# A change to a kernel

A Trainium2 kernel in raw Bass. Each change is traced through the code before it is run; then its result is given, and at the end why.

## The inputs

From the reference program:

~~~python
D_MODEL = 1024
BATCH = 1
SEQ = 256
DEPTH = 1
CHUNK = 64
EPS = 1e-6
A_HEADS = 8
A_DK = 128
A_DV = 128
A_QK = A_HEADS * A_DK
A_V = A_HEADS * A_DV
CONV_W = 4
CONV_CH = 2 * A_QK + A_V
B_HEADS = 8
B_DK = 128
B_DV = 128
B_K = B_HEADS * B_DK
B_V = B_HEADS * B_DV
IN_SPLITS = (A_QK, A_QK, A_V, A_HEADS, A_HEADS, A_V, B_K, B_V, B_K, B_V, D_MODEL, D_MODEL)
IN_WIDTH = 3 * A_QK + 2 * A_V + 2 * A_HEADS + 2 * B_K + 2 * B_V + 2 * D_MODEL
N_KEYS = 128
N_EXPERTS = N_KEYS * N_KEYS
P_HEADS = 8
P_DKEY = 256
P_DHALF = P_DKEY // 2
P_TOPK = 16
P_TOKEN_BLOCK = 128
DEPTH_2 = 2
N_MIXERS = 2
N_POOL_LAYERS = (DEPTH_2 + 1) // 2
N_ATTN_LAYERS = DEPTH_2 // 2
ALPHA = (2.0 * DEPTH_2) ** 0.25
BETA = (8.0 * DEPTH_2) ** -0.25
LN_EPS = 1e-5
POOL_WINDOWS = (2, 4, 8, 16)
N_GROUPS = len(POOL_WINDOWS)
GROUP_W = D_MODEL // N_GROUPS
HEAD_DIM = 64
N_HEADS = D_MODEL // (2 * HEAD_DIM)
V_DIM = 2 * HEAD_DIM
D_ATTN = N_HEADS * V_DIM
Q_BLOCK = 128
NUM_BUCKETS = 32
def setup_inputs(seed=0):
    out = dict(first_inputs(seed))
    for name, value in second_inputs(seed + 1).items():
        if name != "x":
            out[name + "_2"] = value
    return out
def setup_inputs(seed=0):
    import zlib
    import numpy as np
    out = dict(_drawn_inputs(seed))
    spreads = {}
    factors = {'a_onorm': 3.794,
     'b_lower_bound': 4.545,
     'b_onorm': 3.921,
     'final_norm': 2.739,
     'pool_scale_2': 8.0,
     'subln_g_2': 8.0}
    for name, (base, spread) in spreads.items():
        noise = np.random.default_rng([zlib.crc32(name.encode()), seed]).standard_normal(out[name].shape)
        drawn = base * np.exp(spread * noise) if base else spread * noise
        out[name] = jnp.asarray(drawn.astype(out[name].dtype))
    for name, factor in factors.items():
        out[name] = (out[name] * factor).astype(out[name].dtype)
    return out
~~~

## The kernel

This version passes the check below. Parts that the changes do not touch are left out, as marked.

~~~python
from contextlib import ExitStack
import numpy as np
import concourse.bass as bass
from concourse import mybir
F32 = mybir.dt.float32
I32 = mybir.dt.int32
U32 = mybir.dt.uint32
ALU = mybir.AluOpType
ACT = mybir.ActivationFunctionType
AX_X = mybir.AxisListType.X
P = 128
D = 1024
T = 256
TILES = T // P
KC = D // P
HEADS = 8
DH = 128
EPS = 1e-6
CONV_W = 4
N_KEYS = 128
TOPK = 16
# ... lines 22 to 35 left out
EARLIER, LATER = slice(0, P // 2), slice(P // 2, P)
BLOCK = P // 2
PANEL = 4096
HALF = 512
# ... lines 40 to 48 left out
PLAN = [("conv", _n["conv"])]
# ... lines 50 to 55 left out
def first_of(plan):
    first, total = {}, 0
# ... lines 58 to 62 left out
IN_WALL, WALL_PANELS = first_of(WEIGHTS)
COUNT = dict(PLAN)
WALL_AT = [IN_WALL[x.split(".")[0]] + q + (x == "qk") for x, n in PLAN for q in range(n)]
HALF_AT = {}
for _name, _n in PLAN:
    HALF_AT[_name] = sum(n for x, n in PLAN if FIRST[x] < FIRST[_name]
                         and not x.startswith("down") and "." not in x)
# ... lines 70 to 95 left out
def pool_matrices():
    s, t = np.meshgrid(np.arange(T), np.arange(T), indexing="ij")
    groups = [((s <= t) & (s > t - w)) / np.minimum(t + 1, w) - (s == t) for w in WINDOWS]
    m = np.stack(groups, 1).astype(np.float32)
    return np.ascontiguousarray(m.reshape(TILES, P, len(WINDOWS), T).transpose(1, 0, 2, 3))
# ... lines 101 to 104 left out
GATE_A, Q_A, K_A, V_A, F_B, I_B, Q_B, GATE_B, MIX_A, MIX_B = range(PARTS)
SCRATCH = TILES * PARTS * D
STATE_A, STATE_B, KEPT_IN = 12, 13, 14
KEPT = SCRATCH + D * KEPT_IN
NORM_G, NORM_B = SCRATCH + 10 * D, SCRATCH + 11 * D
LOW_0, LOW_1 = KEPT, SCRATCH + D * STATE_B
POOL_AT = SCRATCH
H2, DIAGS = MIX_A, MIX_B
A_LOG, IOTA, MINUS_HALF = 256, 720, 744
ROW_STATS, GAIN, FIRST_STATS = 480, 472, 112
ONCE = ("first_square", "first_variance", "first_scale", "scale_spread", "scales_kept", "minus_half", "bt", "zeros", "exp_a", "z_abs", "ln", "beta", "low_diff", "q_dec", "kb", "k_dec", "q_dec_b", "k_dec_b", "low", "lam_sums", "lam_exp")
DOWN_PRODUCTS = 6
PER_TILE = {"neg_top": 2, "N_l": LEVELS - 1, "both": 2 * LEVELS, "sum_read": 2, "a_kept": 2, "p": 2 * HEADS,
            "best_less_max": 5, "gate_exp": 5, "experts_named": 5, "gates_made": 5, "down_product": DOWN_PRODUCTS}
class Signal:
    def __init__(self, ctx, nc, name):
        self.sem = ctx.enter_context(nc.semaphore(name))
        self.base = 0
    def count(self, n):
        return self.sem, self.base + n
class Chain:
    def __init__(self, ctx, nc, name):
        self.sem = ctx.enter_context(nc.semaphore(name))
        self.n, self.turn = 0, 0
    def next(self):
        self.n += 1
        return self.sem
    def made(self, behind=0):
        return self.sem, self.turn + (self.n - behind)
# ... lines 134 to 151 left out
class Core:
    def __init__(self, nc, ctx, dram):
        self.nc, self.dram = nc, dram
        self.sb = lambda name, shape, dt=F32: ctx.enter_context(nc.sbuf_tensor(name, shape, dt))
        self.panels = self.sb("panels", [P, 2, PANEL])
# ... lines 157 to 160 left out
        self.xT = self.sb("xT", [P, KC, T])
# ... lines 162 to 164 left out
        self.ps = ctx.enter_context(nc.psum_tensor("ps", [P, 8, HALF], F32))
        sig = lambda name: Signal(ctx, nc, name)
        self.panel_loaded = [sig("panel_loaded0"), sig("panel_loaded1")]
        self.half_done = sig("half_done")
        self.panel_done = sig("panel_done")
        self.bank_read = [sig(f"bank_read{b}") for b in range(4)]
        self.bank_uses = [1] * 4
# ... lines 172 to 176 left out
        self.loaded, self.consts_loaded = sig("loaded"), sig("consts_loaded")
# ... lines 178 to 196 left out
        self.dve_chain = Chain(ctx, nc, "dve_chain")
        self.w_bt = self.sb("w_bt", [P, KC, 16])
        self.w_conv = self.sb("w_conv", [P, 3 * HEADS, CONV_W])
        self.bt = self.sb("bt", [P, 32])
# ... lines 201 to 205 left out
    def up(self, name):
        self.risen[name] = self.risen.get(name, 0) + 1
        return self.flag(name)
    def at(self, name, m=0, n=1):
        return self.flag(name), PER_TILE.get(name, 1) * m + n
    def mat(self, name):
        return self.mats[:, MAT[name], :]
    def area(self, at, *shape):
        n = int(np.prod(shape))
        v = self.main[:, at:at + n]
        if len(shape) == 2:
            return v.rearrange("p (a b) -> p a b", a=shape[0])
        if len(shape) == 3:
            return v.rearrange("p (a b c) -> p a b c", a=shape[0], b=shape[1])
        return v
# ... lines 221 to 224 left out
    def stream(self, sp, name, less=0, ahead=None):
        first, n = FIRST[name] + 2, min(COUNT[name], N_PANELS - FIRST[name] - 2) - less
        wall = self.dram["wall"]
        at = WALL_AT[first:first + max(n, 0)]
        if n // 2 > 1 and at == list(range(at[0], at[0] + n)) and not name.startswith("down"):
            pair = wall[at[0]:at[0] + n // 2 * 2].rearrange("(g s) p n -> g s p n", s=2)
            with sp.Fori(0, n // 2) as i:
                for par in range(2):
                    slot = (first + par) % 2
                    sp.wait_ge(self.panel_done.sem, 2 * i + (first + par - 1))
                    sp.dma_start(self.panels[:, slot, :], pair[i, par])\
                      .then_inc(self.panel_loaded[slot].sem, 16)
            loaded = n // 2 * 2
        else:
            loaded = 0
        for q in range(loaded, n):
            slot = (first + q) % 2
            sp.wait_ge(self.panel_done.sem, first + q - 1)
            used = PANEL if not name.startswith("down") or q != DOWN_PANELS - 3 else (FF_T - 4 * (DOWN_PANELS - 1)) * D
            sp.dma_start(self.panels[:, slot, 0:used], wall[at[q]][:, 0:used]).then_inc(self.panel_loaded[slot].sem, 16)
            if ahead == q:
                sp.dma_start(self.area(D * QK_FIRST, PANEL), wall[IN_WALL["qk"]]).then_inc(self.first_qk_loaded.sem, 16)
# ... lines 247 to 262 left out
        slot = (first + par) % 2
        pe.wait_ge(self.panel_loaded[slot].sem, 16 * i + 16 * ((first + par) // 2 + 1))
        return slot
    def panel_of(self, pe, name, q):
        return self.wait_panel(pe, name, q // 2, q % 2)
# ... lines 268 to 282 left out
    def read_beside(self, act, m, n):
        name, q, j = BESIDE[m][n]
        bank = 2 * ((FIRST[name] + q) % 2)
# ... lines 286 to 288 left out
        else:
            done = self.half_done if j == 0 else self.panel_done
            bank += j
            act.wait_ge(done.sem, (HALF_AT[name] if j == 0 else FIRST[name]) + q + 1)
        if x == "b_q":
            ins = act.activation(self.part(m, Q_B)[:, 4 * q:4 * q + 4, :],
                                 self.ps[:, bank, :].rearrange("p (k t) -> p k t", k=4), ACT.Silu)
        else:
# ... lines 297 to 301 left out
            ins = act.activation(self.row(j, at)[:, q * HALF:(q + 1) * HALF], self.ps[:, bank, :], func)
        ins.then_inc(self.bank_read[bank].sem, 1)
    def product_of_tile(self, pe, name, q, actT, channel_major):
        slot = self.wait_panel(pe, name, q // 2, q % 2)
        w = self.panels[:, slot, :].rearrange("p (k n) -> p k n", k=KC)
        bank = 2 * slot
        pe.wait_ge(self.bank_read[bank].sem, self.bank_uses[bank])
        self.bank_uses[bank] += 1
        if channel_major:
            for t in range(4):
                for k in range(KC):
                    mm = pe.matmul(self.ps[:, bank, t * P:(t + 1) * P], w[:, k, t * P:(t + 1) * P],
                                   actT[:, k, :], start=(k == 0), stop=(k == KC - 1))
        else:
            for k in range(KC):
                mm = pe.matmul(self.ps[:, bank, :], actT[:, k, :], w[:, k, :],
                               start=(k == 0), stop=(k == KC - 1))
        mm.then_inc(self.panel_done.sem, 1)
    def products_of_tile(self, pe, name, actT, channel_major):
        for q in range(COUNT[name]):
            self.product_of_tile(pe, name, q, actT, channel_major)
def turn_tile(c, pe, src):
    for n in (0, 2):
        pe.wait_ge(c.bank_read[n].sem, c.bank_uses[n])
        c.bank_uses[n] += 1
        for k in range(4):
            at = (2 * n + k) * P
            mm = pe.transpose(c.ps[:, n, k * P:(k + 1) * P], src[:, at:at + P], c.mat("ident"))
        mm.then_inc(c.turned.sem, 1)
def read_turned_tile(c, act, dst, nth):
    for n in (0, 2):
        act.wait_ge(*c.turned.count(2 * nth + n // 2 + 1))
        act.activation(dst[:, 2 * n:2 * n + 4, :], c.ps[:, n, :].rearrange("p (k t) -> p k t", k=4),
                       ACT.Copy).then_inc(c.bank_read[n].sem, 1)
def wait_turned_tile_read(c, pe):
    for n in (0, 2):
        pe.wait_ge(c.bank_read[n].sem, c.bank_uses[n])
BT_BEHIND = (2, 3)
class Project:
# ... lines 341 to 347 stand in the diff
        self.squared = c.area(10 * D, TILES, D)
# ... lines 349 to 354 stand in the diff
    sp.dma_start(c.mat("ident"), c.dram["mats"][:, MAT["ident"], :]).then_inc(c.ident_loaded.sem, 16)
    sp.dma_start(Project(c).gain, c.dram["norm1"]).then_inc(c.gain_loaded.sem, 16)
    sp.dma_start(c.panels[:, 0, :], c.dram["wall"][0]).then_inc(c.panel_loaded[0].sem, 16)
    sp.dma_start(c.w_conv[:, :, :], c.dram["w_conv"]).then_inc(c.loaded.sem, 16)
    sp.dma_start(c.panels[:, 1, :], c.dram["wall"][1]).then_inc(c.panel_loaded[1].sem, 16)
    sp.dma_start(c.w_bt[:, :, :], c.dram["w_bt"]).then_inc(c.loaded.sem, 16)
    for dst, src in ((c.mats[:, 1:, :], c.dram["mats"][:, 1:, :]), (c.masks[:, :, :], c.dram["masks"]),
                     (c.blocks[:, :, :], c.dram["blocks"]),
                     (c.onorm[:, :, :], c.dram["onorms"]), (c.small[:, A_LOG:A_LOG + 8], c.dram["a_log"]),
                     (c.small[:, A_LOG + 8:A_LOG + 16], c.dram["dt_bias"]),
                     (c.small[:, IOTA:IOTA + TOPK], c.dram["iota"]),
# ... lines 366 to 372 stand in the diff
    for m in range(TILES):
        pe.wait_ge(*c.x_loaded[m].count(16))
        for k in range(KC):
            if m == 0 and k % 2 == 0:
                pe.wait_ge(c.bank_read[k // 2].sem, c.bank_uses[k // 2])
                c.bank_uses[k // 2] += 1
            mm = pe.transpose(t.turned(c, k)[:, m * P:(m + 1) * P], c.x[:, m, k * P:(k + 1) * P], c.mat("ident"))
            if m == 1 and k % 2:
                mm.then_inc(c.up("x_chunks"), 1)
    pe.wait_ge(*c.at("first_scale"))
    for m in range(TILES):
        mm = pe.matmul(t.scale_rows[:, m * P:(m + 1) * P], t.scale[:, m:m + 1].broadcast_to([P, P]),
# ... lines 385 to 391 stand in the diff
            m = BT_BEHIND.index(q)
            for k in range(KC):
                mm = pe.matmul(t.bt[:, 16 * m:16 * m + 16], c.xT[:, k, m * P:(m + 1) * P],
# ... lines 395 to 400 stand in the diff
    act.activation(x, x, ACT.Silu).then_inc(c.up("silu"), 1)
def project_scalar(c, act):
    t = Project(c)
    for n in range(4):
        act.sem_inc(c.bank_read[n].sem, 1)
    for n in range(2):
        act.sem_inc(c.pair_read[n].sem, 1)
    act.wait_ge(*c.x_loaded[0].count(16))
    act.activation(t.squared[:, 0, :], c.x[:, 0, :], ACT.Square,
                   accum_out=t.squares[:, 0:1]).then_inc(c.up("first_square"), 1)
    act.wait_ge(*c.at("scale_spread"))
# ... lines 412 to 418 stand in the diff
            else:
                act.wait_ge(c.panel_done.sem, FIRST["conv"] + q + 1)
            act.activation(t.raw[:, 4 * q + 2 * j:4 * q + 2 * j + 2, 3:3 + T],
                           c.ps[:, bank, :].rearrange("p (k t) -> p k t", k=2),
                           ACT.Copy).then_inc(c.bank_read[bank].sem, 1)
        if q == 3:
            act.wait_ge(*c.at("bt_done", 0, 2))
            act.activation(c.bt[:, :], t.bt, ACT.Copy).then_inc(c.up("bt"), 1)
        if q in (2, 4):
            convolved(c, act, q // 2 - 1)
    act.wait_ge(*c.consts_loaded.count(16 * 9))
    d = Delta(c, 0)
    act.activation(d.neg_a, d.a_log, ACT.Exp).then_inc(c.up("exp_a"), 1)
    act.wait_ge(*c.at("z_abs"))
    act.activation(d.lnp, d.z_abs, ACT.Exp, scale=-1.0).then_inc(c.act_chain.next(), 1)
    act.wait_ge(*c.act_chain.made())
    act.activation(d.lnp, d.lnp, ACT.Ln, bias=1.0).then_inc(c.up("ln"), 1)
    act.wait_ge(*c.at("conv", 0, 3))
def project_vector(c, dve):
    t = Project(c)
    dve.memset(t.raw[:, :, 0:3], 0.0).then_inc(c.up("zeros"), 1)
    dve.wait_ge(*c.x_loaded[1].count(16))
    dve.scalar_tensor_tensor(out=t.squared[:, 1, :], in0=c.x[:, 1, :], scalar=1.0, in1=c.x[:, 1, :],
                             op0=ALU.mult, op1=ALU.mult, accum_out=t.squares[:, 1:2]).then_inc(c.dve_chain.next(), 1)
    dve.wait_ge(*c.dve_chain.made())
    dve.wait_ge(*c.at("first_square"))
    dve.tensor_scalar(t.variance, t.squares, 1.0 / D, EPS, ALU.mult, ALU.add).then_inc(c.up("first_variance"), 1)
    dve.wait_ge(*c.gain_loaded.count(16))
    dve.wait_ge(*c.at("scales_kept"))
    for k in range(KC):
        if k % 2 == 0:
            dve.wait_ge(*c.at("x_chunks", 0, k // 2 + 1))
        ins = dve.scalar_tensor_tensor(out=c.xT[:, k, :], in0=t.turned(c, k), scalar=t.gain[:, k:k + 1],
                                       in1=t.scales, op0=ALU.mult, op1=ALU.mult).then_inc(c.up("xT_made"), 1)
# ... lines 453 to 463 stand in the diff
                    out = t.main[:, :, HEADS * Q_A + at + k, :]
                    src = t.raw[:, at + k, tap:tap + T].rearrange("p (m t) -> p m t", m=TILES)
                    w = c.w_conv[:, at + k, tap:tap + 1]
                    if tap == 0:
                        ins = dve.tensor_scalar(out, src, w, None, ALU.mult)
                    else:
                        dve.wait_ge(*c.dve_chain.made(behind=1))
                        ins = dve.scalar_tensor_tensor(out=out, in0=src, scalar=w, in1=out,
                                                       op0=ALU.mult, op1=ALU.add)
                    ins.then_inc(c.dve_chain.next(), 1)
        if q % 2:
            dve.wait_ge(*c.dve_chain.made())
            dve.memset(c.small[:, 700:701], 0.0).then_inc(c.up("conv"), 1)
        if q == 4:
            d, bt = Delta(c, 0), c.bt[:, :].rearrange("p (m n) -> p m n", m=TILES)
            dve.wait_ge(*c.consts_loaded.count(16 * 9))
            dve.wait_ge(*c.at("bt"))
            dve.tensor_tensor(d.z, bt[:, :, 8:16], spread(d.dt_bias, TILES), ALU.add).then_inc(c.dve_chain.next(), 1)
            dve.wait_ge(*c.dve_chain.made())
            dve.scalar_tensor_tensor(out=d.z_abs, in0=d.z, scalar=-1.0, in1=d.z,
                                     op0=ALU.mult, op1=ALU.max).then_inc(c.up("z_abs"), 1)
class Units:
    def __init__(self, c, names):
        self.c, self.names = c, list(names)
        self.at = {x: i for i, x in enumerate(self.names)}
        assert len(self.at) == len(self.names)
        self.n = 0
# ... lines 491 to 520 left out
def gated_norm_vector(c, dve, of, m, o, gate, which, stat, squared, floor=None):
    def step(ins):
        ins.then_inc(c.dve_chain.next(), 1)
        dve.wait_ge(*c.dve_chain.made())
    dve.wait_ge(*c.at(f"{of}_squares", m))
    step(dve.tensor_reduce(stat[:, 0:8], squared, AX_X, ALU.add))
    if floor is None:
        ins = dve.tensor_scalar(stat[:, 8:16], stat[:, 0:8], 1.0 / DH, EPS, ALU.mult, ALU.add)
    else:
        ins = dve.scalar_tensor_tensor(out=stat[:, 8:16], in0=stat[:, 0:8], scalar=1.0 / DH, in1=floor,
# ... lines 531 to 554 left out
class Experts:
    def __init__(self, c, ctx):
# ... lines 557 to 561 left out
        sem = lambda name: ctx.enter_context(nc.semaphore(name))
# ... lines 563 to 582 left out
        self.buf_of, self.before, self.turn = [], [], []
# ... lines 584 to 640 left out
    def add(self, dve, r):
# ... lines 642 to 645 left out
        if q == 0:
            dve.wait_ge(self.c.panel_done.sem, FIRST[f"w_pq.{m}"] + COUNT[f"w_pq.{m}"])
            ins = dve.tensor_scalar(y, v, self.weights[:, m, q:q + 1], None, ALU.mult)
        else:
            dve.wait_ge(self.added, self.of_dve(r))
            ins = dve.scalar_tensor_tensor(out=y, in0=v, scalar=self.weights[:, m, q:q + 1], in1=y,
# ... lines 652 to 694 left out
        banks = [1 - m, 3 - m]
# ... lines 696 to 699 left out
        for half, b in enumerate(banks):
# ... lines 701 to 712 left out
        for half in range(2):
# ... lines 714 to 738 left out
        slot = lambda n: c.area(SCRATCH + D * n, HEADS, P)
# ... lines 740 to 743 left out
        half = lambda n, k: c.area(SCRATCH + D * n + HALF * k, HEADS, BLOCK)
        self.N_in, self.N_off, self.X_in, self.Y_in = half(3, 0), half(3, 1), half(5, 0), half(5, 1)
        self.PX_in, self.N_l_in = half(7, 0), half(8, 0)
        self.weighed, self.kb, self.wT, self.o = self.N_l, self.g_run, self.decay, self.X
        self.v_t = self.v_new = self.vT
        self.u = self.X if m else self.v_new
        self.q_dec, self.e_cols, self.k_dec = self.qT, self.PX, self.k_t
        self.S = slot(STATE_A)
        sm = c.small
        self.beta, self.z, self.z_abs, self.lnp, self.g = (
            sm[:, 16 * n:16 * n + 16].rearrange("p (m h) -> p m h", m=TILES) for n in range(5))
# ... lines 755 to 761 left out
def delta_scalar(c, m, act):
# ... lines 763 to 765 left out
    if m == 0:
        bt = c.bt[:, :].rearrange("p (m n) -> p m n", m=TILES)
# ... lines 768 to 818 left out
def delta_vector(c, m, dve):
    t, un = Delta(c, m), c.un
    name = t.un
    def step(ins):
        ins.then_inc(c.dve_chain.next(), 1)
        dve.wait_ge(*c.dve_chain.made())
    if m == 0:
        dve.wait_ge(*c.at("ln"))
        step(dve.scalar_tensor_tensor(out=t.g, in0=t.z, scalar=0.0, in1=t.lnp, op0=ALU.max, op1=ALU.add))
        dve.wait_ge(*c.at("exp_a"))
        step(dve.scalar_tensor_tensor(out=t.g, in0=t.g, scalar=-1.0, in1=spread(t.neg_a, TILES),
                                      op0=ALU.mult, op1=ALU.mult))
# ... lines 831 to 864 left out
        dve.tensor_tensor(t.q_dec, t.qT, t.e_cols, ALU.mult).then_inc(c.up("q_dec"), 1)
    yield "kk"
    for l in range(LEVELS):
# ... lines 868 to 894 left out
        if l == LAST:
            ins = dve.tensor_scalar(t.Y[EARLIER, :, LATER], y[EARLIER, :, LATER], -1.0, None, ALU.mult)
        elif l == LAST - 1:
            dve.tensor_tensor(t.Y[EARLIER, :, EARLIER], t.Y_in[EARLIER], y[EARLIER, :, 0:BLOCK], ALU.subtract)
            ins = dve.tensor_tensor(t.Y[LATER, :, LATER], t.Y_in[LATER], y[LATER, :, 0:BLOCK], ALU.subtract)
        else:
            ins = dve.tensor_tensor(t.Y_in, t.Y_in, y[:, :, 0:BLOCK], ALU.subtract)
# ... lines 902 to 909 left out
                dve.tensor_tensor(t.kb, t.k_t, along(t.e_g[:, 0:8], DH), ALU.mult).then_inc(c.up("kb"), 1)
            else:
                step(dve.tensor_tensor(t.e_end, t.weight, t.e_g[:, 8:16], ALU.mult))
                dve.tensor_tensor(t.k_dec, t.k_t, along(t.e_end, DH), ALU.mult).then_inc(c.up("k_dec"), 1)
# ... lines 914 to 918 left out
        dve.tensor_tensor(t.v_new, t.u, un.view(name("ws")), ALU.subtract).then_inc(un.freed(name("ws")), 1)
# ... lines 920 to 924 left out
def delta_tensor(c, m, pe):
    t, un = Delta(c, m), c.un
    name = t.un
    ones, ident, after = c.mat("ones"), c.mat("ident"), c.mat("after")
# ... lines 929 to 945 left out
        pe.wait_ge(*un.emptied(name(x)))
        for h in range(HEADS):
            mm = pe.transpose(un.view(name(x))[:, h, :], src[:, h, :], ident)
        mm.then_inc(un.filled(), 1)
    if m == 0:
# ... lines 951 to 956 stand in the diff
    pe.wait_ge(*c.at("g_run", m))
    wide("decay", after, t.g_run)
    if m:
        wide("g_cols", ones, t.g_run)
    pe.wait_ge(*un.emptied(name("g_rows")))
    for n, mat in enumerate(("upto", "after")):
        mm = pe.matmul(un.view(name("g_rows"), 2)[:, 0, 8 * n:8 * n + 8], c.mat(mat),
                       t.g[:, m, :], start=True, stop=True)
# ... lines 965 to 1032 left out
class Hgrn:
    def __init__(self, c, m):
        self.gate, self.f, self.v, self.qT = (c.part(m, a) for a in (GATE_B, F_B, I_B, Q_B))
        slot = lambda n: c.area(SCRATCH + D * n, HEADS, P)
        if m == 0:
            self.a_qk, self.k_t, self.log_f = slot(9), slot(10), slot(11)
            self.both, self.kT, self.span = c.part(0, Q_A), c.part(0, K_A), c.part(1, F_B)
        else:
            self.both, self.a_qk, self.log_f, self.k_t, self.kT, self.span = (slot(n) for n in range(6))
        self.a_in = c.area(SCRATCH + D * (STATE_A if m else STATE_B), HEADS, BLOCK)
        self.lb, self.lb1 = c.part(1, I_B), c.part(1, Q_B)
        self.sums = self.o = self.log_f
        self.e_b, self.q_dec, self.k_dec, self.squared = self.span, self.both, self.k_t, self.a_qk
        self.S = slot(STATE_B)
        self.stat = c.small[:, 304 + 32 * m:336 + 32 * m]
        self.un = lambda name: f"hgrn{m}.{name}"
# ... lines 1049 to 1060 left out
    act.activation(t.k_t, t.f, ACT.Copy, scale=-1.0, bias=1.0).then_inc(c.up("k_b"), 1)
# ... lines 1062 to 1105 left out
def hgrn_vector(c, m, dve):
    t, un = Hgrn(c, m), c.un
    name = t.un
    def step(ins):
        ins.then_inc(c.dve_chain.next(), 1)
        dve.wait_ge(*c.dve_chain.made())
# ... lines 1112 to 1129 left out
        dve.tensor_tensor(t.k_dec, t.k_t, t.span, ALU.mult).then_inc(c.up("k_dec_b"), 1)
    yield "same"
    halves = lambda x, l: x.rearrange("p h (b s t) -> p (h b) s t", s=2, t=1 << l)
    for stop in hgrn_steps(m):
# ... lines 1134 to 1154 left out
        elif stop.startswith("pick"):
            dve.wait_ge(*un.full(name(f"a{l}")))
            dve.wait_ge(*un.read_out(name(f"a{l - 1}" if l else "same")))
            if l == LAST:
                ins = dve.tensor_copy(t.a_qk[EARLIER, :, LATER], un.view(name(f"a{l}"))[EARLIER, :, LATER])
            else:
                ins = dve.copy_predicated(out=t.a_in, mask=spread(c.masks[:, l, :], HEADS),
# ... lines 1162 to 1166 left out
        dve.tensor_tensor(t.q_dec, t.qT, t.e_b, ALU.mult).then_inc(c.up("q_dec_b"), 1)
# ... lines 1168 to 1190 left out
        mm = pe.transpose(un.view(name("k_t"))[:, h, :], t.k_t[:, h, :], c.mat("ident"))
# ... lines 1192 to 1241 left out
        slot = lambda n, *shape: c.area(base + D * n, *shape)
# ... lines 1243 to 1248 left out
        at = lambda n, *shape: c.area(base + 512 * n, *shape)
# ... lines 1250 to 1260 left out
        self.iota, self.total = c.small[:, IOTA:IOTA + TOPK], c.small[:, 408 + 8 * m:416 + 8 * m]
# ... lines 1262 to 1298 left out
    def project(j, half=None):
        name, bank = t.pq, 2 * ((FIRST[t.pq] + j) % 2)
# ... lines 1301 to 1320 left out
        bank, uses = pq_at[first // 2]
# ... lines 1322 to 1369 left out
    def project(j, half=None):
        bank = 2 * ((FIRST[t.pq] + j) % 2)
# ... lines 1372 to 1409 left out
    def step(ins):
        ins.then_inc(chain.next(), 1)
        dve.wait_ge(*chain.made())
# ... lines 1413 to 1429 left out
        bank = 2 * ((t.first + q) % 2)
        at = c.x[:, m, q * HALF:(q + 1) * HALF]
# ... lines 1432 to 1445 left out
        at = at.bitcast(U32)
# ... lines 1447 to 1466 left out
        shape = [P, n, TOPK, TOPK]
# ... lines 1468 to 1470 left out
        gates, total = t.gates[:, first:first + n, :], t.total[:, first:first + n]
# ... lines 1472 to 1484 left out
        for x, half in zip(half_at, halves):
# ... lines 1486 to 1494 left out
        step(dve.scalar_tensor_tensor(out=named[0], in0=named[0], scalar=float(N_KEYS), in1=named[1],
                                      op0=ALU.mult, op1=ALU.add))
# ... lines 1497 to 1527 left out
        c.stream(sp, t.pq, less=2 * m)
    second_early_sync(c, sp)
def mixers_order():
# ... lines 1531 to 1734 left out
    part("pool0", "ln")
# ... lines 1736 to 1740 left out
def units_in(order):
    units = []
    for of, stop in order:
        m = int(of[-1]) if of[-1].isdigit() else 0
        table = {"delta": delta_units(m), "hgrn": hgrn_units(m), "tile": CHOOSE_UNITS}.get(of[:-1], {})
        units += [f"{'choose' if of.startswith('tile') else of[:-1]}{of[-1]}.{x}" for x in table.get(stop, [])]
    return units + [f"attention.{x}" for x in ATTENTION_UNITS]
# ... lines 1748 to 1753 stand in the diff
        return LEVELS
    if name in ONCE:
        return 1
    return TILES * PER_TILE.get(name, 1) * (4 if name.startswith("ln_") else 3 if name in ("x_turned", "xT_read") else 1)
# ... lines 1758 to 1765 left out
def mixers(c, out):
    nc, order = c.nc, mixers_order()
    c.conv_uses = [n + 1 for n in c.bank_uses]
# ... lines 1769 to 1812 left out
class Second:
    def __init__(self, c, m):
        slot = lambda n, *shape: c.area(D * n, *(shape or (D,)))
        self.x = c.x[:, m, :]
        self.xT = c.xT[:, :, m * P:(m + 1) * P]
        self.final_row = slot(10)
        self.mats = [slot(17, len(WINDOWS), T), slot(19)[:, 0:512].rearrange("p (g t) -> p g t", g=len(WINDOWS))]
        self.pool_w = slot(32, 2 * len(WINDOWS), 2 * P)
        self.pool_scale = slot(20)
        self.normed = slot(23) if m == 0 else self.x
        self.first = slot(23)
        self.pooled = slot(24 if m == 0 else 13, KC, P)
        self.mixed = slot(25 if m == 0 else 14)
        self.centred, self.squared = (slot(8), slot(24)) if m == 0 else (slot(15), slot(14))
        self.rows = [(slot(a), slot(a + 1)) for a in (21, 11, 21, 11)]
        self.stat = c.small[:, 440 + 16 * m:456 + 16 * m]
        self.banks = c.ps[:, 4 + 2 * m:6 + 2 * m, :].rearrange("p b n -> p (b n)")
        self.sums = c.row_sums[:, m, :]
# ... lines 1831 to 1846 left out
    def step(ins):
        ins.then_inc(c.dve_chain.next(), 1)
        dve.wait_ge(*c.dve_chain.made())
# ... lines 1850 to 1862 left out
    step(dve.scalar_tensor_tensor(out=t.x, in0=t.normed, scalar=ALPHA, in1=t.mixed,
                                  op0=ALU.mult, op1=ALU.add, accum_out=t.sums[:, 0:1]))
# ... lines 1865 to 1876 left out
        mm = pe.matmul(out, t.first[:, n * P:(n + 1) * P], t.mats[0][:, n // 2, m * P:(m + 1) * P],
                       start=True, stop=(m == 0))
# ... lines 1879 to 1903 left out
def norm_vector(c, idx, m, dve, parts=1):
# ... lines 1905 to 1937 left out
def products_by_tile(c, pe, name, panels, m, channel_major, halves=(0, 1)):
    for q in panels:
        slot = c.panel_of(pe, name, q)
# ... lines 1941 to 1960 left out
def products_of_both(c, pe, name, panels, halves=(0, 1), made=None):
    for q in panels:
        slot = c.panel_of(pe, name, q)
        w = c.panels[:, slot, :].rearrange("p (k n) -> p k n", k=KC)
        for j in halves:
            bank = 2 * slot + j
            pe.wait_ge(c.bank_read[bank].sem, c.bank_uses[bank])
            c.bank_uses[bank] += 1
            for t in range(2):
                for k in range(KC):
                    if made and j == 0 and t == 0:
                        pe.wait_ge(*c.at(made, 0, k + 1))
                    at = (2 * j + t) * P
                    mm = pe.matmul(c.ps[:, bank, t * T:(t + 1) * T], w[:, k, at:at + P], c.xT[:, k, :],
                                   start=(k == 0), stop=(k == KC - 1))
            mm.then_inc((c.half_done if j == 0 else c.panel_done).sem, 1)
# ... lines 1977 to 1986 left out
    def __init__(self, c, u):
        slot = lambda n, *shape: c.area(D * n, *shape)
        half = KC // 2
        self.xT = [[c.xT[:, half * k:half * k + half, m * P:(m + 1) * P] for k in range(2)] for m in range(TILES)]
        self.xs = {n: c.area(D * 17 + HALF * at, half, P) for at, n in enumerate((1, 2, 3, 4))}
        self.ws = {n: slot(at, half, 2 * P) for at, n in zip(((28, 29, 30, 31), (7, 9, 16, 34))[u % 2], (1, 3, 2, 4))}
        parts = c.area(D * 13, 4, 2, P)
        self.one, self.total, self.with_five, self.with_seven = (parts[:, n] for n in range(4))
        self.up = c.area(D * 15, 2, TILES, P)
        self.gate = c.area(FF_T * T + HALF * (u % 2), 2, TILES, P)
        i, q = SEVENS[u]
        first = 4 * ((FF_PANELS - 1 - q) % 2)
        banks = c.ps[:, first:first + 4, :].rearrange("p b (h k t) -> p b h k t", h=2, k=2)
        self.products = {n: banks[:, at // 2, at % 2] for at, n in enumerate((1, 2, 3, 5, 7, 6, 4))}
    def of_panel(self, c, slot):
        w = c.panels[:, slot, :].rearrange("p (k n) -> p k n", k=KC)
        half = KC // 2
        return [[w[:, half * k:half * k + half, 2 * P * n:2 * P * (n + 1)] for n in range(2)] for k in range(2)]
# ... lines 2005 to 2009 left out
    def product(n, a, b):
        for j in range(2):
            for k in range(KC // 2):
                mm = pe.matmul(t.products[n][:, j, :], b[:, k, j * P:(j + 1) * P], a[:, k, :],
                               start=(k == 0), stop=(k == KC // 2 - 1))
        return mm
# ... lines 2016 to 2044 left out
    def step(ins):
        ins.then_inc(c.dve_chain.next(), 1)
        dve.wait_ge(*c.dve_chain.made())
# ... lines 2048 to 2069 left out
    def step(ins):
        ins.then_inc(c.dve_chain.next(), 1)
        dve.wait_ge(*c.dve_chain.made())
# ... lines 2073 to 2085 left out
DOWN_SEVENS = FF_T // 4 - 1
class DownSeven:
    BANK = {1: 4, 2: 5, 3: 6, 5: 7, 7: 0, 6: 1, 4: 2}
    def __init__(self, c, i, q):
        slot = lambda n, *shape: c.area(D * n, *shape)
        hidden = c.area(0, FF_T, T)
        at = NTH_SEVEN[i, FF_PANELS - 1] + 1 + q
        self.hidden = [[hidden[:, 4 * q + 2 * k:4 * q + 2 * k + 2, m * P:(m + 1) * P] for k in range(2)]
                       for m in range(TILES)]
        sums = slot(32 + q % 2, 4, 2, P)
        self.hs = {n: sums[:, n - 1] for n in (1, 2, 3, 4)}
        self.ws = {n: slot(s, 2, HALF) for s, n in zip(((28, 29, 30, 31), (7, 9, 16, 34))[at % 2], (1, 3, 2, 4))}
        self.products = {n: c.ps[:, b, :] for n, b in self.BANK.items()}
        kept = [c.area(D * 19 + HALF * n, HALF) for n in range(4)]
        self.one, self.with_six, self.with_seven, self.with_five = kept
        self.x = [[c.x[:, m, HALF * h:HALF * (h + 1)] for h in range(2)] for m in range(TILES)]
    def of_panel(self, c, slot):
        w = c.panels[:, slot, :].rearrange("p (k n) -> p k n", k=4)
        return [[w[:, 2 * k:2 * k + 2, HALF * n:HALF * (n + 1)] for n in range(2)] for k in range(2)]
# ... lines 2105 to 2131 left out
    def product(n, a, b):
        for k in range(2):
            mm = pe.matmul(t.products[n], a[:, k, :], b[:, k, :], start=(q == 0 and k == 0),
                           stop=(q == DOWN_SEVENS - 1 and k == 1))
        if q == DOWN_SEVENS - 1 and n != 4:
            mm.then_inc(c.up("down_product"), 1)
        return mm
# ... lines 2139 to 2158 left out
    def step(ins):
        ins.then_inc(c.dve_chain.next(), 1)
        dve.wait_ge(*c.dve_chain.made())
# ... lines 2162 to 2264 left out
    def __init__(self, c):
        slot = lambda n, *shape: c.area(D * n, *shape)
        self.qkT, self.v = slot(0, 2 * HEADS, T), slot(4, TILES, HEADS, DH)
        self.aT, self.a0T, self.o = slot(6, HEADS * TILES, P), slot(24, HEADS, P), slot(17, TILES, HEADS, DH)
        self.squared = slot(9, HEADS, DH)
        self.first_qk, self.first_banks = slot(QK_FIRST, KC, HALF), 2 * (1 - FIRST["qk"] % 2)
        self.bias = slot(26, HEADS, T)
        self.s = [slot(28, 2 * HEADS, P), slot(30, 2 * HEADS, T)]
        at = D * 25
        self.lam_p, self.unseen = c.area(at, 4, HEAD_DIM), c.area(at + 256, P)
        self.lam_prod = c.area(at + 384, 2, HEAD_DIM)
        sm = c.small
        self.lam = sm[:, 32:36]
        self.stat = [sm[:, 64:96], sm[:, 144:176]]
        self.top, self.total = ([sm[:, at + 16 * m:at + 16 * m + 16] for m in range(TILES)] for at in (0, 96))
        self.un = lambda name: f"attention.{name}"
def attention_tensor(c, pe):
# ... lines 2282 to 2305 left out
    def scores(m, n):
# ... lines 2307 to 2310 left out
        for k in range(per):
            h, half = divmod(n * per + k, 2)
# ... lines 2313 to 2437 left out
def attention_vector(c, dve):
    t, un = Attention(c), c.un
    name = t.un
    def step(ins):
        ins.then_inc(c.dve_chain.next(), 1)
        dve.wait_ge(*c.dve_chain.made())
# ... lines 2444 to 2453 left out
    def scored(g, m, n):
# ... lines 2455 to 2458 left out
        for k in range(per // 2):
            h = HEADS // 2 * g + n * per // 2 + k
            ins = dve.scalar_tensor_tensor(
# ... lines 2462 to 2470 left out
    def weighed(g, m):
        rows = slice(HEADS * g, HEADS * (g + 1))
        total, s = t.total[m][:, rows], t.s[m][:, rows, :]
# ... lines 2474 to 2503 left out
    for m in range(TILES):
        for q in range(COUNT["w_o"]):
            bank = wait_product(c, dve, "w_o", q, m)
            at = c.x[:, m, q * HALF:(q + 1) * HALF]
            dve.scalar_tensor_tensor(out=at, in0=at, scalar=ALPHA, in1=c.ps[:, bank, :], op0=ALU.mult,
                                     op1=ALU.add, accum_out=c.row_sums[:, m, q:q + 1])\
               .then_inc(c.bank_read[bank].sem, 1)
        for q in range(COUNT["w_o"]):
            bank = 2 * ((FIRST["w_o"] + q) % 2) + m
            dve.wait_ge(c.bank_read[bank].sem, c.uses_at["w_o"][bank])
        all_of(norm_vector(c, 2, m, dve, parts=2))
def early_roots_gpsimd(c, pool):
    minus_half, first = c.small[:, MINUS_HALF:MINUS_HALF + 8], Project(c)
    pool.memset(minus_half, -0.5).then_inc(c.up("minus_half"), 1)
# ... lines 2518 to 2523 stand in the diff
        pool.tensor_tensor(d.root, d.k_size, minus_half, ALU.pow).then_inc(c.up("k_root"), 1)
    t = Tile(c, 0)
    pool.wait_ge(*c.at("x_mean"))
    pool.tensor_tensor(t.stat[:, 3:4], t.stat[:, 1:2], minus_half[:, 0:1], ALU.pow).then_inc(c.up("x_root"), 1)
def second_gpsimd(c, pool):
    minus_half = c.small[:, MINUS_HALF:MINUS_HALF + 8]
    def ln(idx, m):
        stat = Second(c, m).stat
        pool.wait_ge(*c.at("ln_variance", 2 * idx + m))
        pool.tensor_tensor(stat[:, 8:9], stat[:, 6:7], minus_half[:, 0:1], ALU.pow).then_inc(c.up("ln_root"), 1)
# ... lines 2534 to 2536 left out
    pool.tensor_tensor(stat[:, 3:4], stat[:, 1:2], minus_half[:, 0:1], ALU.pow).then_inc(c.up("y_root"), 1)
    pool.wait_ge(*c.at("ln_root", 0))
    ln(0, 1)
    for m in range(TILES):
        ln(1, m)
    for m in range(TILES):
        ln(2, m)
def second_tensor(c, pe):
    pe.wait_ge(*c.at("sum_read", 0, 2))
    c.uses_at["ff0"] = list(c.bank_uses)
# ... lines 2547 to 2633 left out
def laid_out(inputs):
# ... lines 2635 to 2637 left out
    q, k, v, beta, alpha, a_gate, b_f, b_i, b_q, b_gate, g_a, g_b = (slice(x, y) for x, y in zip(at[:-1], at[1:]))
    wall = [panel_columns(w_in[:, s]) for s in (q, k, v, a_gate, b_f, b_i, b_q, b_gate, g_a, g_b)]
# ... lines 2640 to 2651 left out
    wall = np.concatenate(wall, 0)
# ... lines 2653 to 2683 left out
def kernel(**inputs):
# ... lines 2685 to 2688 left out
    dram = {n: nc.dram_tensor("in_" + n, v.shape, mybir.dt.from_np(v.dtype), kind="ExternalInput").ap()
# ... lines 2690 to 2694 left out
~~~

## The check

Each version is built for the chip and then run in the instruction-level simulator with its race detector on. The run must end, and the outputs must be finite and agree with the reference within bounds. A version can fail by a data race, a semaphore race, a deadlock, NaN or inf, wrong values, a read of memory that it has not written, or a refusal by the build. The simulator fills memory that was never written with NaN and refuses most reads of bytes that still belong to an earlier tile. The race detector takes semaphore waits and drains, with what follows from them, as order. Queue order serves between TensorE's matmuls and transposes, except in the row-tile case below; on another engine it does not order a compute instruction's write after an earlier compute instruction's read, whatever the distance. It also counts as data races, when nothing orders them, two engines on one PSUM bank and 32-partition quadrant, reads included; two matmuls from different row tiles of one tiling mode into one bank and quadrant; and two Pool instructions in which different Q7 cores both read or both write the same 16 partitions, the cores being counted from each operand's start partition. A wait on an engine's compute instruction covers its earlier compute instructions. Most reads of SBUF or PSUM bytes last written under another tensor's name are refused, padding included.

## Change 1, to the kernel above

~~~diff
--- before.py
+++ after.py
@@ -341,7 +341,7 @@
     def __init__(self, c):
         self.raw = c.area(SCRATCH, 3 * HEADS, T + 4)
         self.main = c.main[:, 0:SCRATCH].rearrange("p (m n t) -> p m n t", m=TILES, t=P)
-        self.bt = c.ps[:, 4, 0:32]
+        self.bt = c.ps[:, 7, T:T + 32]
         self.gain = c.small[:, GAIN:GAIN + KC]
         stats = c.small[:, FIRST_STATS:FIRST_STATS + 6].rearrange("p (n m) -> p n m", m=TILES)
         self.squares, self.variance, self.scale = (stats[:, n, :] for n in range(3))
@@ -349,6 +349,103 @@
         self.scale_rows, self.scales = c.ps[:, 4, 0:T], c.area(8 * D, T)
     def turned(self, c, k):
         return c.ps[:, k // 2, k % 2 * T:(k % 2 + 1) * T]
+class ConvSeven:
+    def __init__(self, c, q):
+        slot = lambda n, *shape: c.area(D * n, *shape)
+        half = KC // 2
+        self.xT = [[c.xT[:, half * k:half * k + half, m * P:(m + 1) * P] for k in range(2)] for m in range(TILES)]
+        self.xs = {n: c.area(D * 6 + HALF * at, half, P) for at, n in enumerate((1, 2, 3, 4))}
+        self.ws = {n: slot(at, half, 2 * P) for at, n in zip(((27, 28, 29, 30), (31, 32, 35, 36))[q % 2], (1, 3, 2, 4))}
+        parts = c.area(D * 9, 4, 2, P)
+        self.one, self.total, self.with_five, self.with_seven = (parts[:, n] for n in range(4))
+        banks = c.ps[:, 4 * (q % 2):4 * (q % 2) + 4, :].rearrange("p b (h k t) -> p b h k t", h=2, k=2)
+        self.products = {n: banks[:, at // 2, at % 2] for at, n in enumerate((1, 2, 3, 5, 7, 6, 4))}
+        raw = Project(c).raw
+        self.out = [[raw[:, 4 * q + 2 * n:4 * q + 2 * n + 2, 3 + P * m:3 + P * m + P] for n in range(2)]
+                    for m in range(TILES)]
+    def of_panel(self, c, slot):
+        w = c.panels[:, slot, :].rearrange("p (k n) -> p k n", k=KC)
+        half = KC // 2
+        return [[w[:, half * k:half * k + half, 2 * P * n:2 * P * (n + 1)] for n in range(2)] for k in range(2)]
+def conv_seven_sync(c, sp):
+    for q in range(COUNT["conv"]):
+        slot = q % 2
+        sp.wait_ge(c.panel_done.sem, q + 1)
+        if q:
+            sp.wait_ge(*c.at("conv_w", 0, 4 * q))
+        sp.dma_start(c.panels[:, slot, :], c.dram["wall"][WALL_AT[q + 2]]).then_inc(c.panel_loaded[slot].sem, 16)
+def conv_seven_tensor(c, q, pe):
+    t, slot = ConvSeven(c, q), c.panel_of(pe, "conv", q)
+    (b11, b12), (b21, b22) = t.of_panel(c, slot)
+    (a11, a12), (a21, a22) = t.xT
+    def product(n, a, b):
+        for j in range(2):
+            for k in range(KC // 2):
+                mm = pe.matmul(t.products[n][:, j, :], b[:, k, j * P:(j + 1) * P], a[:, k, :],
+                               start=(k == 0), stop=(k == KC // 2 - 1))
+        return mm
+    if q == 1:
+        pe.wait_ge(*c.at("scales_kept"))
+    elif q == 2:
+        for bank in range(4):
+            pe.wait_ge(c.bank_read[bank].sem, c.bank_uses[bank])
+    else:
+        pe.wait_ge(*c.at("conv_sums", 0, q - 2))
+    product(1, a11, b11)
+    product(2, a12, b21).then_inc(c.half_done.sem, 1)
+    pe.wait_ge(*c.at("conv_xs"))
+    product(3, t.xs[4], b22).then_inc(c.panel_done.sem, 1)
+    for at, (n, a) in enumerate(((5, t.xs[1]), (7, t.xs[3]), (6, t.xs[2]), (4, a22))):
+        pe.wait_ge(*c.at("conv_w", 0, 4 * (q - 1) + at + 1))
+        mm = product(n, a, t.ws[(1, 3, 2, 4)[at]])
+        if n == 6:
+            mm.then_inc(c.up("conv_six"), 1)
+    mm.then_inc(c.up("conv_four"), 1)
+def conv_seven_scalar(c, q, act):
+    t = ConvSeven(c, q)
+    act.wait_ge(c.half_done.sem, HALF_AT["conv"] + q + 1)
+    if q > 1:
+        act.wait_ge(*c.at("conv_sums", 0, q - 1))
+    act.activation(t.one, t.products[1], ACT.Copy).then_inc(c.up("conv_one"), 1)
+def conv_x_vector(c, dve):
+    t = ConvSeven(c, 1)
+    (a11, a12), (a21, a22) = t.xT
+    def step(ins):
+        ins.then_inc(c.dve_chain.next(), 1)
+        dve.wait_ge(*c.dve_chain.made())
+    step(dve.tensor_tensor(t.xs[1], a21, a22, ALU.add))
+    step(dve.tensor_tensor(t.xs[2], t.xs[1], a11, ALU.subtract))
+    step(dve.tensor_tensor(t.xs[4], a12, t.xs[2], ALU.subtract))
+    dve.tensor_tensor(t.xs[3], a11, a21, ALU.subtract).then_inc(c.up("conv_xs"), 1)
+def conv_seven_vector(c, q, dve):
+    t = ConvSeven(c, q)
+    p, ((o11, o12), (o21, o22)) = t.products, t.out
+    def step(ins):
+        ins.then_inc(c.dve_chain.next(), 1)
+        dve.wait_ge(*c.dve_chain.made())
+    dve.wait_ge(*c.at("conv_one", 0, q))
+    dve.tensor_tensor(o11, p[2], t.one, ALU.add).then_inc(c.dve_chain.next(), 1)
+    dve.wait_ge(*c.at("conv_six", 0, q))
+    step(dve.tensor_tensor(t.total, p[6], t.one, ALU.add))
+    dve.tensor_tensor(t.with_seven, p[7], t.total, ALU.add).then_inc(c.dve_chain.next(), 1)
+    step(dve.tensor_tensor(t.with_five, p[5], t.total, ALU.add))
+    dve.tensor_tensor(o12, p[3], t.with_five, ALU.add).then_inc(c.dve_chain.next(), 1)
+    step(dve.tensor_tensor(o22, p[7], t.with_five, ALU.add))
+    dve.wait_ge(*c.at("conv_four", 0, q))
+    dve.tensor_tensor(o21, t.with_seven, p[4], ALU.subtract).then_inc(c.up("conv_sums"), 1)
+    dve.wait_ge(*c.at("conv_sums", 0, q))
+def conv_seven_gpsimd(c, q, pool):
+    t, slot = ConvSeven(c, q), c.panel_of(pool, "conv", q)
+    (b11, b12), (b21, b22) = t.of_panel(c, slot)
+    done = 4 * (q - 1)
+    if q > 2:
+        pool.wait_ge(*c.at("conv_four", 0, q - 2))
+    pool.tensor_tensor(t.ws[1], b12, b11, ALU.subtract).then_inc(c.up("conv_w"), 1)
+    pool.tensor_tensor(t.ws[3], b22, b12, ALU.subtract).then_inc(c.up("conv_w"), 1)
+    pool.wait_ge(*c.at("conv_w", 0, done + 1))
+    pool.tensor_tensor(t.ws[2], b22, t.ws[1], ALU.subtract).then_inc(c.up("conv_w"), 1)
+    pool.wait_ge(*c.at("conv_w", 0, done + 3))
+    pool.tensor_tensor(t.ws[4], t.ws[2], b21, ALU.subtract).then_inc(c.up("conv_w"), 1)
 def project_sync(c, sp):
     for m in range(TILES):
         sp.dma_start(c.x[:, m, :], c.dram["x"][m]).then_inc(c.x_loaded[m].sem, 16)
@@ -366,7 +463,7 @@
                      (c.area(LOW_0, D), c.dram["rows"][ROW["b_low0"]]),
                      (c.area(LOW_1, D), c.dram["rows"][ROW["b_low1"]])):
         sp.dma_start(dst, src).then_inc(c.consts_loaded.sem, 16)
-    c.stream(sp, "conv")
+    conv_seven_sync(c, sp)
 def project_tensor(c, pe):
     t = Project(c)
     pe.wait_ge(*c.ident_loaded.count(16))
@@ -385,7 +482,10 @@
                        c.mat("ident"), start=True, stop=True)
     mm.then_inc(c.up("scale_spread"), 1)
     for q in range(COUNT["conv"]):
-        products_of_both(c, pe, "conv", (q,), made="xT_made" if q == 0 else None)
+        if q == 0:
+            products_of_both(c, pe, "conv", (q,), made="xT_made")
+        else:
+            conv_seven_tensor(c, q, pe)
         if q == BT_BEHIND[0]:
             pe.wait_ge(*c.loaded.count(32))
         if q in BT_BEHIND:
@@ -395,6 +495,7 @@
                                c.w_bt[:, k, :], start=(k == 0), stop=(k == KC - 1))
             mm.then_inc(c.up("bt_done"), 1)
     pe.wait_ge(*c.consts_loaded.count(16 * 9))
+    pe.wait_ge(*c.at("conv_sums", 0, COUNT["conv"] - 2))
 def convolved(c, act, n):
     act.wait_ge(*c.at("conv", 0, n + 1))
     x = Project(c).main[:, :, HEADS * (Q_A + n):HEADS * (Q_A + n + 1), :]
@@ -412,7 +513,9 @@
     act.activation(t.scales, t.scale_rows, ACT.Copy).then_inc(c.up("scales_kept"), 1)
     act.wait_ge(*c.at("zeros"))
     for q in range(COUNT["conv"]):
-        for j in range(2):
+        if q:
+            conv_seven_scalar(c, q, act)
+        for j in range(2 if q == 0 else 0):
             bank = 2 * ((FIRST["conv"] + q) % 2) + j
             if j == 0:
                 act.wait_ge(c.half_done.sem, HALF_AT["conv"] + q + 1)
@@ -453,11 +556,17 @@
         if k % 2:
             dve.wait_ge(*c.at("xT_made", 0, k + 1))
             dve.sem_inc(c.bank_read[k // 2].sem, 1)
+    dve.wait_ge(*c.at("xT_made", 0, KC))
+    conv_x_vector(c, dve)
     dve.wait_ge(*c.loaded.count(32))
     for q in range(COUNT["conv"]):
+        if q:
+            dve.wait_ge(*c.dve_chain.made())
+            conv_seven_vector(c, q, dve)
         for j in range(2):
             bank = 2 * ((FIRST["conv"] + q) % 2) + j
-            dve.wait_ge(c.bank_read[bank].sem, c.conv_uses[bank] + q // 2 + 1)
+            if q == 0:
+                dve.wait_ge(c.bank_read[bank].sem, c.conv_uses[bank] + 1)
             at = 4 * q + 2 * j
             for tap in range(CONV_W):
                 for k in range(2):
@@ -951,6 +1060,8 @@
         pe.wait_ge(*c.at("bt"))
     yield "norm"
     pe.wait_ge(*c.at("silu", 0, 2))
+    if m == 0:
+        pe.wait_ge(*c.at("conv_sums", 0, COUNT["conv"] - 1))
     turned("k_t", t.kT)
     turned("q_t", t.qT)
     yield "turn"
@@ -1748,6 +1859,8 @@
 def per_kernel(name):
     if name in ("conv", "silu"):
         return 3
+    if name.startswith("conv_"):
+        return {"conv_xs": 1, "conv_w": 4 * (COUNT["conv"] - 1)}.get(name, COUNT["conv"] - 1)
     if name in ("x_chunks", "xT_made"):
         return {"x_chunks": KC // 2, "xT_made": KC}[name]
     if name in ("spans_made", "decayed"):
@@ -2518,6 +2631,8 @@
     pool.wait_ge(*c.at("minus_half"))
     pool.wait_ge(*c.at("first_variance"))
     pool.tensor_tensor(first.scale, first.variance, minus_half[:, 0:TILES], ALU.pow).then_inc(c.up("first_scale"), 1)
+    for q in range(1, COUNT["conv"]):
+        conv_seven_gpsimd(c, q, pool)
     for m in range(TILES):
         d = Delta(c, m)
         pool.wait_ge(*c.at("k_size", m))
~~~

### Trace

1. Hunks in order.
- `self.bt` moves from bank 4, columns 0:32, to bank 7, columns 256:288.
- `ConvSeven` and its helpers are added. They use xs at `D*6`, parts at `D*9`, ws at slots 27 to 32, 35 and 36, PSUM banks `4*(q%2)` to +3, and semaphores `conv_w`, `conv_xs`, `conv_one`, `conv_six`, `conv_four`, `conv_sums`.
- `conv_seven_sync` replaces `c.stream(sp, "conv")`.
- The tensor loop uses `products_of_both` for q=0 and `conv_seven_tensor` for q=1..5, plus a closing wait on `conv_sums`.
- The scalar loop copies product 1 for q≥1 and keeps the old bank reads for q=0.
- The DVE gains `conv_x_vector` before its loop and `conv_seven_vector` in it, and its bank waits stay only for q=0.
- `delta_tensor` waits for `conv_sums` 5, `per_kernel` counts the new names, and the Pool builds ws for q=1..5.

2. Panel streaming. `COUNT["conv"]` is 3072/512 = 6. The new loop loads panels 2 to 7 into slot q%2 after `panel_done >= q+1`. The old stream had first=2 and waited for `first+q-1`, which is the same number. Could a load overwrite a panel that the Pool still reads? For q=1 the load of panel 3 also waits for `conv_w` 4, the Pool's last op on panel 1. For q=5 it waits for 20, the final total. On the PE side `panel_done` rises at product 3 (b22), after products 1 (b11) and 2 (b21), and matmuls complete in program order. Both readers are covered.

3. Deadlock. PE q=1 needs `scales_kept`, `conv_xs` and `conv_w` 1..4. The DVE makes xs before its q=0 taps, needing only xT, and the Pool needs panel 1 and nothing from PE. PE q=3 needs `conv_sums` 1, which needs `conv_one` 1 and `conv_four` 1, both from q=1. ACT at q=2 issues `conv_one` 2 before `convolved` waits for `conv` 1, which the DVE gives after its q=1 taps. Pool q=3 needs `conv_four` 1. ACT's `bt_done` 2 wait comes from PE q=3. No cycle appears.

4. Banks inside one product set. Positions 0..6 put products 1 and 2 in the first bank, 3 and 5 in the second, 7 and 6 in the third, and 4 alone in the fourth. ACT reads product 1 after `half_done`, raised by product 2, so the first bank is no longer written. The DVE reads product 2 after `conv_one`, so ACT is finished there. The DVE reads 6, 7, 5 and 3 after `conv_six`, and PE is then writing only product 4 in the fourth bank. The layout keeps the engines apart within one panel.

5. Reuse across panels. q=1 uses banks 4..7, where `scale_rows` held bank 4; `scales_kept` closes that. q=2 uses banks 0..3: the bank uses are 3, 3, 2, 2, covering ACT's reads of q=0 and the DVE's xT reads. q=3 reuses 4..7 after `conv_sums` 1, the DVE's last read of q=1's products. These are ordered, for the ConvSeven products themselves.

6. Now the moved `bt`. `BT_BEHIND = (2, 3)`, and its matmuls write `c.ps[:, 7, 256:288]`. For odd q the product 4 position is 6, so it is bank 4+3=7, columns 0:256. Columns are disjoint, but a different address in the same bank and quadrant still collides, the Trainium skill's PSUM page says; reads count too. What orders the bt matmuls against the DVE's read of `p[4]`?

7. First trip, q=2, bt for m=0. The DVE reads q=1's `p[4]` from bank 7 in `dve.tensor_tensor(o21, t.with_seven, p[4], ALU.subtract)`, raising `conv_sums` to 1. PE at q=2 takes the `elif q == 2` branch, which waits only for `bank_read`[0..3]. Its other waits are `panel_loaded` for panel 2 (loaded after `panel_done` 1), `conv_xs`, `conv_w` 5..8 and `loaded` 32. Could one carry `conv_sums` 1 indirectly? The Pool at q=2 skips its `conv_four` wait (`q > 2` is false), and never waits on the DVE's sums. The bank reads come from ACT's q=0 copies and the DVE's xT stage, all before q=1's sums. So nothing orders the DVE read before the bt write of bank 7.

8. Second trip, q=3, bt for m=1. PE waited for `conv_sums` 1 at the top, then ran product 4 into bank 7, raising `conv_four` to 3, and at once issues the bt matmuls into bank 7. The DVE waits exactly for `conv_four` 3 and reads bank 7. The write and the read are both released by the same matmul, with no edge between them. ACT's `act.activation(c.bt[:, :], t.bt, ACT.Copy)` after `bt_done` 2 is likewise not ordered with that DVE read; ACT has waited only for `conv_sums` 2. Two pairs of engines are unordered on all four quadrants.

9. Does ACT's bt read meet q=5's writes? PE q=5 waits for `conv_sums` 3, but the DVE's third sums do not wait for ACT's `bt` copy; the DVE waits for `bt` only after its q=4 taps. Before PE q=5 writes bank 7, it needs `conv_w` 17..20; the Pool at q=5 waits for `conv_four` 3. None follows the bt copy. The bank 7 write at q=5 is therefore a further possible overlap, in product 4's columns.

10. DVE intermediate values. `total` is followed by a step before with_seven and with_five; with_five is stepped before o12 and o22. o21 reads with_seven, written before the stepped with_five, so the later wait covers it. Taps for q start after `conv_sums` q. The output writes go to raw columns 3:259, and the zeros fill 0:3. Each ws set is rebuilt after `conv_four` q-2. Pool operands are all SBUF, as its lack of PSUM access requires.

11. Space: xs covers slots 6 and 7, parts slot 9, and raw ends at 6240 elements past `SCRATCH`, about slot 26.1, below ws at 27. LOW_1 is slot 33 and LOW_0 is slot 34, both outside ws. The size of `main` is in left-out lines.

12. Weighing. The sums and the buffers hold up, and no deadlock was found. The bt matmuls in bank 7 have no order against the DVE's reads of product 4 at q=2 and again at q=3, where both follow directly from `conv_four`. The forecast is that the race detector reports a PSUM bank conflict between PE and DVE on bank 7.

Verdict before the run: it fails with a data race (chance of passing: 6 in 100).

### Result

The version failed with a data race.

~~~text
PsumBankConflict: PSUM bank conflict (core 0): PE WRITE(ps) and the earlier DVE READ(ps) both use PSUM bank 7, partitions 0-31, and nothing orders them: the earlier instruction is DVE instruction #38 and engine PE is only synchronized with DVE instructions through #15.
Prior Instruction I-8651 : DVE TensorTensor wait:S[conv_four]>=1 out=[dt.float32@main_set+21651:[[37888, 128], [260, 2], [1, 128]]] in=[dt.float32@main_set+9984:[[37888, 128], [1, 256]], dt.float32@ps_set+3584:[[4096, 128], [1, 256]]] op=AluOpType.subtract  update:S[conv_sums]++1
Current Instruction I-251 :  PE Matmult wait:S[loaded]>=32 out=[dt.float32@ps_set+3840:[[4096, 128], [1, 16]]] in=[dt.float32@w_bt_set:[[128, 128], [1, 16]], dt.float32@xT_set:[[2048, 128], [1, 128]]] start_tensor_calc=True stop_tensor_calc=False tile_size=(128, 128) tile_position=(0, 0) 
~~~

## Trying a fix

Step 7 found the reported pair: DVE #38 reads q=1's `p[4]` at `ps_set+3584` and raises `conv_sums` to 1; PE I-251, bt's m=0 matmul at `ps_set+3840`, never waits for it. Steps 8 and 9 name the same gap at q=3 and q=5.

~~~diff
--- before.py
+++ after.py
@@ -486,4 +486,6 @@
             products_of_both(c, pe, "conv", (q,), made="xT_made")
         else:
+            if q == BT_BEHIND[1] + 2:
+                pe.wait_ge(*c.at("bt"))
             conv_seven_tensor(c, q, pe)
         if q == BT_BEHIND[0]:
@@ -491,4 +493,5 @@
         if q in BT_BEHIND:
             m = BT_BEHIND.index(q)
+            pe.wait_ge(*c.at("conv_sums", 0, 2 * m + 1))
             for k in range(KC):
                 mm = pe.matmul(t.bt[:, 16 * m:16 * m + 16], c.xT[:, k, m * P:(m + 1) * P],
~~~

PE now waits for `conv_sums` 1 and 3 before the bt matmuls, and for `bt` before q=5 rewrites bank 7; `bt_done` 2 carries the third sums to ACT. No cycle shows: ACT issues `conv_one` 3 before waiting for `bt_done`, and the DVE needs `bt` only after its q=4 taps. The message's row length, 37888, holds slot 36. Left-out uses of slots 27 to 36 and of the bank counts remain the risk. Chance of passing: 77 in 100.

The patched version passed the check.

The run confirms that the waits close the reported race and that nothing deadlocks; no hunk ran alone, and the patched version was not run on a chip. It cures the fault. PE now waits for the DVE's first sums at q=2 and for its third at q=3, and at q=5 products in banks 4 to 6 wait for `bt` too; a wait before product 4 would do. "the same gap" at q=5 is PE's write against ACT's copy.

## Why change 1 failed

The Trainium skill's PSUM page sets the rule: two engines must not be in one bank and quadrant at once, reads included, so disjoint columns do not help.

In the earlier kernel bt sat in bank 4, while the conv products used banks 0 to 3.

A run on a chip would be spoiled if the accesses overlap: that page gives `PSUM_COLLISION`, and the colliding reader mostly gets wrong data.

The trace in hindsight. The forecast was right, and step 7 decided it with exactly the reported pair.
Step 8 is false in "both released by the same matmul": `conv_four` 3 releases only the DVE's read, and the m=1 bt matmuls carry no wait and merely queue behind product 4. Step 12 repeats this in "both follow directly from `conv_four`": the bt matmuls wait for no `conv_four` at q=2 either.
The further overlaps of steps 8 and 9 were not reported, since the first run stopped at q=2's pair. The patched version orders them all: `conv_sums` 3 comes before the m=1 bt matmuls, and so before ACT's copy, and `bt` before panel 5's products.
Step 11 left the size of `main` open; the message's row of 37888 = 37·1024 elements covers slot 36.

To carry over. When a small PSUM result moves into a bank that other products also use, list every engine's reads and writes of that whole bank in the same 32-partition quadrants and find what orders each pair from two different engines, even where the columns are disjoint.
